# A change to a kernel

A Trainium2 kernel in raw Bass. Each change is traced through the code before it is run; then its result is given, and at the end why.

## The inputs

From the reference program:

~~~python
D_MODEL = 1024
BATCH = 1
SEQ = 128
DEPTH = 2
DEC_BATCH = 1
DEC_SEQ = 512
PAST_LEN = 128
GRID_W = 64
N_HEADS = 8
N_KV = 2
HEAD_DIM = 64
GQA = N_HEADS // N_KV
WINDOW = 128
BLOCK = 128
ATT_SCALE = HEAD_DIM ** -0.5
ROPE_BASE = 10000.0
ROPE_PAIRS = HEAD_DIM // 4
DN_HEADS = 4
DK = 128
DV = 128
DN_CONV = 5
CHUNK = 64
N_DIR = 2
ATT_Q = N_HEADS * HEAD_DIM
ATT_KV = N_KV * HEAD_DIM
DN_QK = DN_HEADS * DK
DN_V = DN_HEADS * DV
DN_CONV_CH = 2 * DN_QK + DN_V
MIX_WIDTH = ATT_Q + DN_V
IN_DIM = ATT_Q + 2 * ATT_KV + DN_CONV_CH + DN_V + 2 * N_DIR * DN_HEADS
SPLIT_POINTS = (ATT_Q, ATT_Q + ATT_KV, ATT_Q + 2 * ATT_KV, ATT_Q + 2 * ATT_KV + DN_CONV_CH,
                ATT_Q + 2 * ATT_KV + DN_CONV_CH + DN_V,
                ATT_Q + 2 * ATT_KV + DN_CONV_CH + DN_V + N_DIR * DN_HEADS)
N_EXPERTS = 16
N_GROUPS = 4
EXPERTS_PER_GROUP = N_EXPERTS // N_GROUPS
TOP_K = 2
D_FF = 512
EPS = 1e-6
kernel_name = "hybrid_swa_gdn_grouped_moe_diffusion_step"
~~~

The reference program's inputs, by name, type and shape:

~~~text
x_prompt: float32 [1, 128, 1024]
x_sample: float32 [1, 512, 1024]
cache_k: float32 [1, 2, 128, 2, 64]
cache_v: float32 [1, 2, 128, 2, 64]
state_dn: float32 [1, 2, 2, 4, 128, 128]
c: float32 [1, 1024]
c_ctx: float32 [1024]
w_ada: float32 [2, 1024, 6144]
b_ada: float32 [2, 6144]
norm_attn: float32 [2, 1024]
norm_ffn: float32 [2, 1024]
w_in: float32 [2, 1024, 2832]
conv_w: float32 [2, 5, 1536]
a_log: float32 [2, 2, 4]
dt_bias: float32 [2, 2, 4]
q_norm: float32 [2, 64]
k_norm: float32 [2, 64]
sink: float32 [2, 8]
o_norm: float32 [2, 128]
w_out: float32 [2, 1024, 1024]
router_w: float32 [1024, 16]
router_bias: float32 [16]
w_gate: float32 [2, 16, 1024, 512]
w_up: float32 [2, 16, 1024, 512]
w_down: float32 [2, 16, 512, 1024]
~~~

## The kernel

This version passes the check below. Parts that the changes do not touch are left out, as marked.

~~~python
from contextlib import ExitStack
import concourse.bass as bass
from concourse import mybir
import math
import numpy as np
ALU = mybir.AluOpType
ACT = mybir.ActivationFunctionType
AX = mybir.AxisListType
F32 = mybir.dt.float32
I32 = mybir.dt.int32
F32R = mybir.dt.float32r
P = 128
D = 1024
KD = D // P
DEPTH = 2
SETUP_LAYERS = (0,)
SEQ, DEC_SEQ, PAST = 128, 512, 128
NT = (SEQ + DEC_SEQ) // P
T = NT * P
GRID_W = 64
NH, NKV, HD = 8, 2, 64
GQA = NH // NKV
NDIR, DH, DK = 2, 4, 128
NCONV = 5
CONV_CH = 3 * DH * DK
CT = CONV_CH // P
ATT_Q, ATT_KV = NH * HD, NKV * HD
DNV = DH * DK
Q0, CONV0 = 0, ATT_Q + 2 * ATT_KV
Z0 = CONV0 + CONV_CH
AB0 = Z0 + DNV
IN_DIM = AB0 + 2 * NDIR * DH
NE, NG, EPG = 16, 4, 4
FF = 512
KF = FF // P
EPS = 1e-6
ATT_SCALE = HD ** -0.5
ROPE_BASE, PAIRS = 10000.0, HD // 4
HB = 64
LEVELS = [2, 4, 8, 16, 32]
BF16 = mybir.dt.bfloat16
PIECES, PIECE = 6, 2048
MAXC = 2 * T // P + NE - 1
ZERO = 256
BIG = 1e30
LINE = 2 + SEQ + 4 + DEC_SEQ + 2
OUTL = LINE - 4
LAT = SEQ + 4
# ... lines 49 to 53 left out
def constants():
# ... lines 55 to 76 left out
    at, cols, out = 0, {}, []
    for name, a in parts.items():
        a = np.asarray(a, np.float32)
        cols[name] = (at, at + a.shape[1])
        at += a.shape[1]
        out.append(a)
    return cols, np.ascontiguousarray(np.concatenate(out, axis=1))
# ... lines 84 to 91 left out
class Phase:
    def __init__(self, nc, ctx, name, l=0):
        self.nc, self.ctx, self.name, self.l, self.sems, self.soft = nc, ctx, name, l, [], []
    def sb(self, name, shape, dt=F32):
        return self.ctx.enter_context(self.nc.sbuf_tensor(f"{self.name}_{name}_{self.l}", shape, dt))
    def sem(self, name):
# ... lines 98 to 110 left out
class Chain:
    def __init__(self, eng, sem):
        self.eng, self.sem, self.n = eng, sem, 0
# ... lines 114 to 121 left out
class Modulation:
    ROUNDS, COLS, STRIP = 3, 2048, 32
    def __init__(self, ph, G, A, l, slots, banks, tag, gains=None, rows=None):
        self.G, self.A, self.l, self.ring, self.slots, self.banks = G, A, l, slots, len(slots), banks
        self.rows = ph.sb(tag + "mod", [P, self.ROUNDS, 512]) if rows is None else rows
        self.bias = ph.sb(tag + "ada_bias", [P, self.ROUNDS, 512])
        self.gains = ph.sb(tag + "gains", [P, 512])[:, :] if gains is None else gains
        self.loaded = [ph.sem(f"{tag}ada_loaded{i}") for i in range(self.slots)]
        self.cleared, self.small_in = ph.sem(tag + "ada_cleared"), ph.sem(tag + "ada_small_in")
        self.item_done, self.row_ready, self.rows_out = (ph.sem(tag + n) for n in ("ada_item", "mod_ready", "mod_out"))
# ... lines 132 to 135 left out
        A, l = self.A, self.l
# ... lines 137 to 150 left out
    def pe_item(self, pe, n):
# ... lines 152 to 156 left out
        for j in range(4):
            at = self.STRIP * j
            mm = pe.matmul(self.G.ps[at:at + self.STRIP, bank, :], self.G.condT[:, k, :], self.ring[slot][:, j * 512:(j + 1) * 512],
                           start=(k == 0), stop=(k == KD - 1))
        mm.then_inc(self.item_done, 1)
# ... lines 162 to 173 left out
    def store(self, eng):
        eng.wait_ge(self.row_ready, self.READY)
        dst = self.A.mod_rows[self.l].rearrange("c (r j n) -> c r j n", j=4, n=512)
        for j in range(4):
            eng.dma_start(dst[:, :, j, :], self.rows[self.STRIP * j:self.STRIP * j + 2, :, :]).then_inc(self.rows_out, 16)
        eng.wait_ge(self.rows_out, 16 * 4)
def setup_phase(nc, A, G, layers):
    with ExitStack() as ctx:
        ph = Phase(nc, ctx, "setup")
# ... lines 183 to 187 left out
        const_in, c_in, x_in = ph.sem("const_in"), ph.sem("c_in"), ph.sem("x_in")
        act_c, pe_c, cond_ready = ph.sem("act_c"), ph.sem("pe_c"), ph.sem("cond_ready")
        NITEM = Modulation.ROUNDS * KD
        blocks = ExitStack()
        block = blocks.enter_context(nc.Block())
        @block.sync
        def _(sp):
# ... lines 195 to 207 left out
        def _(pool):
# ... lines 209 to 211 left out
        def _(act):
# ... lines 213 to 219 left out
        def _(pe):
# ... lines 221 to 228 left out
        def _(dve):
# ... lines 230 to 241 left out
            dve.tensor_copy(G.onesb[:, :], G.c("ones"))
            dve.tensor_copy(G.beforeb[:, :], G.c("before"))
            for d, tri in ((0, "upper"), (1, "lower")):
                dve.tensor_scalar(G.maskb[:, d, :], G.c(tri), 1.0, BIG, ALU.subtract, ALU.mult)
# ... lines 246 to 253 stand in the diff
        self.ss = ph.sb("ss", [P, NT])
        self.lnv = ph.sb("lnv", [P, NT])
        self.rstd = ph.sb("rstd", [P, NT])
        self.mod_in, self.sq, self.lns, self.rs = (ph.sem(n) for n in ("mod_in", "sq_done", "ln_done", "rstd_ready"))
        self.scaled, self.h_ready = ph.sem("h_scaled"), ph.sem("h_ready")
        self.turned, self.act_took, self.dve_took = ph.sem("h_turned"), ph.sem("act_took"), ph.sem("dve_took")
    def load(self, eng):
        base = self.which * 3 * D
        eng.dma_start(self.shift[:, :, :], self.A.mod_rows[self.l][:, base:base + D].partition_broadcast(P)).then_inc(self.mod_in, 16)
        eng.dma_start(self.scale[:, :, :], self.A.mod_rows[self.l][:, base + D:base + 2 * D].partition_broadcast(P)).then_inc(self.mod_in, 16)
    def act_stats(self, act):
        G = self.G
        for t in range(NT):
            if t:
                act.wait_ge(self.sq, t)
            act.activation(self.junk, G.x[:, t, :], ACT.Square, accum_out=self.ss[:, t:t + 1]).then_inc(self.sq, 1)
        act.wait_ge(self.sq, NT)
        act.activation(self.lnv[:, :], self.ss[:, :], ACT.Ln, bias=G.eps[:, :], scale=1.0 / D).then_inc(self.lns, 1)
# ... lines 272 to 280 stand in the diff
            dve.wait_ge(self.rs, 1)
            dve.wait_ge(self.mod_in, 32)
        if t >= self.nrow:
            dve.wait_ge(self.turned, 2 * (t - self.nrow) + 2)
        dve.scalar_tensor_tensor(out=self.rows[:, b, :], in0=G.x[:, t, :], scalar=self.rstd[:, t:t + 1],
                                 in1=self.scale[:, c, :], op0=ALU.mult, op1=ALU.mult).then_inc(self.scaled, 1)
        dve.wait_ge(self.scaled, t + 1)
        dve.tensor_tensor(self.rows[:, b, :], self.rows[:, b, :], self.shift[:, c, :], ALU.add).then_inc(self.h_ready, 1)
        if t:
            self.dve_take(dve, t - 1)
# ... lines 291 to 304 stand in the diff
                tr = pe.transpose(self.G.ps[:, 2 * (t % 2) + half, k * P:(k + 1) * P],
                                  self.rows[:, t % self.nrow, at:at + P], self.G.c("ident"))
            tr.then_inc(self.turned, 1)
def projection_phase(nc, l, A, G, M):
    QKH = NH + NKV
# ... lines 310 to 316 stand in the diff
            at[0] += math.prod(shape)
# ... lines 318 to 325 stand in the diff
        xa, lo, hi, nb, lnb = (ph.sb(n, [P, NT, NDIR * DH]) for n in ("xa", "lo", "hi", "nb", "lnb"))
        shift, scale = flat(ada.shift), flat(ada.scale)
        sq = shift[:, 0:2 * OUTL].rearrange("p (a n) -> p a n", a=2)
# ... lines 329 to 339 stand in the diff
            return G.qkv[:, t, 0:QKH * HD].rearrange("p (h d) -> p h d", d=HD)
        NTURN = 2 * NT + 1
        def take_turn(op, eng, n, sem, **kw):
            eng.wait_ge(s_["turn_p"], n + 1)
            bank = G.ps[:, 4 + n % 4, :]
            if n < NT:
                ins = op(M.qT[:, :, n * P:(n + 1) * P], bank.rearrange("p (k n) -> p k n", k=4), **kw)
            else:
# ... lines 348 to 365 stand in the diff
                        sp.dma_start(gain[:, NH:, :], A.k_norm[l:l + 1, :].unsqueeze(1).to_broadcast([P, NKV, HD])).then_inc(s_["small_in"], 16)
                        sp.dma_start(dtb[:, :], A.dt_bias[l:l + 1].rearrange("a d h -> a (d h)").to_broadcast([P, NDIR * DH])).then_inc(s_["small_in"], 16)
                        sp.dma_start(alog[:, :], A.a_log[l:l + 1].rearrange("a d h -> a (d h)").to_broadcast([P, NDIR * DH])).then_inc(s_["small_in"], 16)
                        sp.dma_start(kctx[:, :], A.cache_k[0, l:l + 1].rearrange("a s k d -> (a s) (k d)")).then_inc(s_["ctx_in"], 16)
                sp.wait_ge(s_["k_rows"], 1)
                sp.dma_start(A.new_k[0, l:l + 1].rearrange("a s k d -> (a s) (k d)"), G.qkv[:, 0, ATT_Q:ATT_Q + ATT_KV]).then_inc(s_["kv_out"], 16)
                sp.dma_start(A.new_v[0, l:l + 1].rearrange("a s k d -> (a s) (k d)"), G.qkv[:, 0, ATT_Q + ATT_KV:]).then_inc(s_["kv_out"], 16)
                sp.wait_ge(s_["kv_out"], 32)
# ... lines 374 to 413 stand in the diff
                pe.wait_ge(s_["ctx_in"], 16)
                for n in range(NTURN):
                    if n >= 4:
                        pe.wait_ge(s_["turn_v" if n % 2 else "turn_a"], (n - 4) // 2 + 1)
                    bank = G.ps[:, 4 + n % 4, :]
                    if n < NT:
                        for k in range(GQA):
                            tr = pe.transpose(bank[:, k * P:(k + 1) * P], G.qkv[:, n, 2 * k * HD:2 * (k + 1) * HD], G.c("ident"))
                    else:
                        u = n - NT
                        tr = pe.transpose(bank[:, 0:P], kctx[:, :] if u == NT else G.qkv[:, u, ATT_Q:ATT_Q + ATT_KV], G.c("ident"))
# ... lines 425 to 431 stand in the diff
                    for ct in range(2 * t, min(2 * t + 2, NQK)):
                        pe.wait_ge(s_["norm_sq_done"], ct + 1)
                        if ct >= 2:
                            pe.wait_ge(s_["norm_ln_done"], 2 * (ct - 1))
                        for at, n, b in segs:
                            mm = pe.matmul(G.ps[:, 2 * (ct % 2) + b, 0:n], G.c("ones"), sq[:, ct % 2, at:at + n],
# ... lines 438 to 444 stand in the diff
                pe.wait_ge(s_["norm_ln_done"], 2 * NQK)
                for which, sem, taken in ((2, "vt_p", "v_taken"), (1, "kt_p", "k_taken")):
                    for t in range(NT):
                        if which == 1 and t == 0:
# ... lines 449 to 451 left out
                        for h in range(DH):
                            tr = pe.transpose(G.ps[:, 2 * (which - 1) + t % 2, h * P:(h + 1) * P],
                                              G.qkvT[:, which * DH + h, tok0(t):tok0(t) + P], G.c("ident"))
                        tr.then_inc(s_[sem], 1)
            @block.scalar
            def _(act):
# ... lines 458 to 468 stand in the diff
                    act.activation(G.qkvT[:, ct, :], cvs[:, ct % RC, :], ACT.Silu).then_inc(s_["silu_done"], 1)
                def square(ct):
                    if ct >= 2:
                        act.wait_ge(s_["ss_p"], ct - 1)
                    act.activation(sq[:, ct % 2, :], G.qkvT[:, ct, :], ACT.Square).then_inc(s_["norm_sq_done"], 1)
                def unit(ct):
                    act.wait_ge(s_["ss_p"], ct + 1)
                    if ct:
                        act.wait_ge(s_["normed"], ct)
                    for at, n, b in segs:
# ... lines 479 to 489 stand in the diff
                    if t >= 2:
                        act.wait_ge(s_["head_ss"], t - 1)
                    act.activation(sqh[:, t % 2, :], G.qkv[:, t, 0:QKH * HD], ACT.Square).then_inc(s_["head_sq"], 1)
                act.wait_ge(s_["head_ss"], NT + 1)
                act.activation(rs[:, :, :], ss[:, :, :], ACT.Ln).then_inc(s_["head_ln"], 1)
                act.wait_ge(s_["head_ln"], 1)
                act.activation(rs[:, :, :], rs[:, :, :], ACT.Exp, scale=-0.5).then_inc(s_["head_rs"], 1)
                act.wait_ge(s_["pads"], 1)
                for ct in range(CT):
# ... lines 499 to 515 stand in the diff
                act.activation(lo[:, :, :], lo[:, :, :], ACT.Exp).then_inc(s_["e1"], 1)
                act.activation(alog[:, :], alog[:, :], ACT.Exp).then_inc(s_["ea"], 1)
                act.activation(nb[:, :, :], G.ab[:, :, NDIR * DH:], ACT.Exp, scale=-1.0).then_inc(s_["nbexp"], 1)
                act.wait_ge(s_["e1"], 1)
                act.activation(lo[:, :, :], lo[:, :, :], ACT.Ln, bias=1.0).then_inc(s_["l1"], 1)
# ... lines 521 to 527 stand in the diff
                        unit(ct)
                act.wait_ge(s_["gc_read"], 1)
                act.activation(M.ecum[:, :, :, :], M.cum[:, :, :, :], ACT.Exp).then_inc(s_["exps"], 1)
                act.activation(M.dec[:, :, :, :], M.dec[:, :, :, :], ACT.Exp).then_inc(s_["exps"], 1)
                act.activation(M.gtot[:, :, :, :], M.gtot[:, :, :, :], ACT.Exp).then_inc(s_["exps"], 1)
                for t in range(NT):
                    act.wait_ge(s_["vt_p"], t + 1)
                    act.activation(M.vrow[:, t, :], G.ps[:, 2 + t % 2, :], ACT.Copy).then_inc(s_["v_taken"], 1)
            @block.vector
            def _(dve):
                ch = Chain(dve, s_["chain"])
                def conv(ct):
                    dve.wait_ge(s_["chan_taken"], 2 * (ct + 1))
                    if ct >= RC:
                        dve.wait_ge(s_["silu_done"], ct - RC + 1)
                    for i in range(NCONV):
                        w = cwT[:, i * CT + ct:i * CT + ct + 1]
                        src, out = raw[:, ct % RC, i:i + OUTL], cvs[:, ct % RC, :]
                        if i:
                            dve.wait_ge(s_["conv_step"], ct * (NCONV - 1) + i)
                            ins = dve.scalar_tensor_tensor(out=out, in0=src, scalar=w, in1=out, op0=ALU.mult, op1=ALU.add)
                        else:
                            ins = dve.tensor_scalar(out, src, w, None, ALU.mult)
                        ins.then_inc(s_["conv_done" if i == NCONV - 1 else "conv_step"], 1)
                def head_sums():
                    for t in range(NT):
                        dve.wait_ge(s_["head_sq"], t + 1)
                        dve.tensor_reduce(ss[:, t, :], sqh[:, t % 2, :].rearrange("p (h d) -> p h d", d=HD), AX.X, ALU.add)\
                           .then_inc(s_["head_ss"], 1)
                    dve.wait_ge(s_["head_ss"], NT)
                    dve.tensor_scalar(ss[:, :, :], ss[:, :, :], 1.0 / HD, EPS, ALU.mult, ALU.add).then_inc(s_["head_ss"], 1)
                def head_rows(t):
                    if t == 0:
                        dve.wait_ge(s_["head_rs"], 1)
# ... lines 562 to 564 left out
                    if t == 0:
                        ins.then_inc(s_["k_rows"], 1)
                        dve.wait_ge(s_["k_rows"], 1)
                        dve.tensor_copy(ss[:, 0, 0:1], rs[:, 0, 0:1]).then_inc(s_["prepped"], 1)
# ... lines 569 to 571 left out
                    for ax in range(2):
                        x0, x1 = hv[:, :, ax, 0, :], hv[:, :, ax, 1, :]
                        c0 = (t - 1) * 2 * PAIRS + ax * PAIRS
                        cos, sin = (row(G.c(n)[:, c0:c0 + PAIRS], QKH) for n in ("cos", "sin"))
# ... lines 576 to 579 left out
                        dve.tensor_tensor(x0, rt[:, 0], rt[:, 1], ALU.subtract)
                        ins = dve.tensor_tensor(x1, rt[:, 2], rt[:, 3], ALU.add)
                        if ax:
                            ins.then_inc(s_["prepped"], 1)
                            dve.wait_ge(s_["prepped"], t + 1)
                        else:
                            ch.link(ins)
                def normalize(ct):
                    dve.wait_ge(s_["rn_done"], ct + 1)
# ... lines 589 to 594 stand in the diff
                dve.wait_ge(s_["cw_ready"], 1)
                for ct in range(CT):
                    conv(ct)
                    if 1 <= ct <= NT:
# ... lines 599 to 605 stand in the diff
                ch.link(dve.tensor_scalar(lo[:, :, :], xa[:, :, :], 0.0, None, ALU.min))
                dve.tensor_tensor(lo[:, :, :], lo[:, :, :], hi[:, :, :], ALU.subtract).then_inc(s_["x_ready"], 1)
                dve.wait_ge(s_["l1"], 1)
                dve.wait_ge(s_["ea"], 1)
                ch.link(dve.tensor_tensor(hi[:, :, :], hi[:, :, :], lo[:, :, :], ALU.add))
                ch.link(dve.tensor_tensor(hi[:, :, :], hi[:, :, :], row(alog[:, :], NT), ALU.mult))
# ... lines 612 to 614 left out
                for d in range(NDIR):
                    ch.link(dve.tensor_copy(M.beta[:, d, :, :], nb[:, :, d * DH:(d + 1) * DH]))
                    ins = dve.tensor_scalar(M.g[:, d, :, :], hi[:, :, d * DH:(d + 1) * DH], -1.0, None, ALU.mult)
# ... lines 618 to 626 left out
                dve.tensor_tensor(M.dec[:, :, :, :], M.gtot[:, :, :, :], M.cum[:, :, :, :], ALU.subtract).then_inc(s_["gc_read"], 1)
                for d in range(NDIR):
# ... lines 629 to 636 left out
def mixer_phase(nc, l, A, G, M):
# ... lines 638 to 641 left out
    with ExitStack() as ctx:
        ph = Phase(nc, ctx, "mixer", l)
        at_u = [0]
        def carve(*shape):
            at_u[0] += math.prod(shape)
            return G.carve(at_u[0] - math.prod(shape), shape)
        E, QK, YF, z, u2, w, oz, Sg = (carve(2, DH, P) for _ in range(8))
        S, pr, pT = carve(2, NDIR, DH, P), carve(NKV, 512), carve(NKV, 512)
# ... lines 650 to 663 left out
        s_ = {n: ph.sem(n) for n in names}
# ... lines 665 to 678 left out
        flat = lambda a: a.rearrange("p h n -> p (h n)")
        half = lambda b: slice(HB * b, HB * (b + 1))
        bank = lambda b: G.ps[:, b, :].rearrange("p (h n) -> p h n", h=DH)
        blocks = lambda b, c=0: G.ps[:, b, 256 * c:256 * (c + 1)].rearrange("p (h n) -> p h n", h=DH)
        with nc.Block() as block:
            @block.sync
            def _(sp):
# ... lines 686 to 688 left out
                if l == 0:
                    dst = A.y_table.rearrange("(p c) n -> p (c n)", p=P).rearrange("p (m n) -> p m n", n=ZERO)
                    sp.dma_start(dst, G.zero[:, :].unsqueeze(1).to_broadcast([P, MAXC * D // ZERO, ZERO])).then_inc(G.y_zero, 16)
# ... lines 692 to 696 left out
            def _(pool):
# ... lines 698 to 728 left out
            def _(pe):
                def scores(n):
# ... lines 731 to 734 left out
                    for kv in range(NKV):
                        mm = pe.matmul(G.ps[:, 4 + kv, 0:k], q(kv), M.kT[half(kv), own[0] * P:own[0] * P + k],
                                       start=True, stop=(t == 0))
                    if t:
                        for kv in range(NKV):
                            mm = pe.matmul(G.ps[:, 4 + kv, k:k + P], q(kv), M.kT[half(kv), T:T + PAST], start=False,
                                           stop=(run[0] == t and t == NT - 1))
                        masks = [(m, x) for m, x in ((0, t - 1), (1, t + 1)) if x in own]
                        for kv in range(NKV):
                            for m, x in masks:
                                a = run.index(x) * P
                                mm = pe.matmul(G.ps[:, 4 + kv, a:a + P], G.eyeb[:, :], G.maskb[:, m, :], start=False,
# ... lines 747 to 757 left out
                def values(n):
# ... lines 759 to 762 left out
                    for i, x in enumerate(run):
                        for kv in range(NKV):
                            v = (vctx[:, half(kv)] if x == NT else
                                 G.qkv[:, x, ATT_Q + ATT_KV + kv * HD:ATT_Q + ATT_KV + (kv + 1) * HD])
                            mm = pe.matmul(G.ps[half(kv), 6, 0:P], v, pT[:, kv, i * P:(i + 1) * P],
# ... lines 768 to 773 left out
                def four(b, lhsT, rhs, sem):
                    for h in range(DH):
                        mm = pe.matmul(G.ps[:, b, h * P:(h + 1) * P], lhsT(h), rhs(h), start=True, stop=True)
                    mm.then_inc(s_[sem], 1)
                def eight(b, c, lhsT, rhs, sem):
                    for h in range(DH):
                        for r in range(2):
                            mm = pe.matmul(G.ps[half(r), b, 256 * c + h * HB:256 * c + (h + 1) * HB],
                                           lhsT(h)[half(r)], rhs(h)[half(r)], start=True, stop=True)
                    mm.then_inc(s_[sem], 1)
                for s in range(NT):
# ... lines 785 to 829 left out
                    for h in range(DH):
                        for d in range(2):
                            mm = pe.matmul(G.ps[half(1 - d), 2, h * HB:(h + 1) * HB], BtL[half(d), h, :],
# ... lines 833 to 842 left out
                    for h in range(DH):
                        for d in range(2):
                            mm = pe.matmul(G.ps[half(d), 3, h * HB:(h + 1) * HB], T1L[half(1 - d), h, :],
# ... lines 846 to 867 left out
            def _(act):
# ... lines 869 to 919 left out
            def _(dve):
# ... lines 921 to 1021 left out
def tail_phase(nc, l, A, G, M, R):
    with ExitStack() as ctx:
        ph = Phase(nc, ctx, "tail", l)
        KA = ATT_Q // P
        NR = 2 * NT
        BM, BL, BO, NOB, BN, BX = 0, 1, 2, 3, 5, 6
        wo, gate, tmp, gain = (G.carve(a, s) for a, s in ((0, (KD, D)), (KD * D, (2, D)), ((KD + 2) * D, (2, 512)), ((KD + 3) * D, (DK,))))
        rows = M.kv[:, 0:3 * D].rearrange("p (b n) -> p b n", n=D)
        sqb = M.kv[:, 0:NT * DNV].rearrange("p (t n) -> p t n", n=DNV)
        mT, hT = G.qkvT[:, 0:DH, 0:T], G.qkvT[:, DH:DH + KD, 0:T]
        def pool_of(buffer):
            flat, at = buffer, [0]
# ... lines 1034 to 1048 left out
        junk, gains, warm = of_qkv(512), of_qkv(512), ph.sb("warm", [P, 2])
# ... lines 1050 to 1072 left out
        s_ = {n: ph.sem(n) for n in names}
        with nc.Block() as block:
            @block.sync
            def _(sp):
# ... lines 1077 to 1081 left out
                for which in range(2):
                    src = A.mod_rows[l][:, (3 + which) * D:(4 + which) * D].rearrange("c (k p) -> c k p", p=P)
# ... lines 1084 to 1102 left out
            def _(pool):
# ... lines 1104 to 1112 left out
            def _(pe):
# ... lines 1114 to 1136 left out
                def logits(t, h):
                    pe.wait_ge(s_["x_took"], 2 * t + h + 1)
                    out = G.ps[:, BM, 0:NE] if t == NT - 1 else G.ps[:, BL, t * NE:(t + 1) * NE]
                    for k in range(4 * h, 4 * h + 4):
                        mm = pe.matmul(out, hT[:, k, t * P:(t + 1) * P], rwc[:, int(t > 0), k, :], start=(k == 0), stop=(k == KD - 1))
# ... lines 1142 to 1155 left out
                for c in range(2):
                    for k in range(KD):
                        mm = pe.matmul(G.ps[:, BL, c * NE:(c + 1) * NE], mcol[:, c * KD + k:c * KD + k + 1].to_broadcast([P, P]),
# ... lines 1159 to 1183 left out
                for t in range(NT):
                    mm = pe.matmul(G.ps[0:NE, BX + 1, 0:1], sel[:, t, :], G.onesb[:, 0:1], start=(t == 0), stop=(t == NT - 1))
                mm.then_inc(s_["cnt_p"], 1)
                for t in range(NT):
                    for u in range(t + 1):
                        mm = pe.matmul(G.ps[:, BX, t * NE:(t + 1) * NE], (G.onesb if u < t else G.beforeb)[:, :], sel[:, u, :],
# ... lines 1190 to 1197 left out
                for i in range(2 * NT):
                    mm = pe.matmul(G.ps[:, BO, 0:2 * MAXC], onep[:, i, :], tokc[:, i].rearrange("p a c -> p (a c)"),
# ... lines 1200 to 1202 left out
            def _(act):
# ... lines 1204 to 1255 left out
            def _(dve):
# ... lines 1257 to 1392 left out
def expert_phase(nc, l, A, G, R):
    with ExitStack() as ctx:
        ph = Phase(nc, ctx, "expert", l)
        raw = R.raw
        w_hi = ph.sb("w_hi", [P, PIECES, PIECE], F32R)
        w_lo = ph.sb("w_lo", [P, PIECES, PIECE], F32R)
        xg = ph.sb("xg", [P, D])
        x_hi, x_lo = (ph.sb(n, [P, KD * P], F32R) for n in ("x_hi", "x_lo"))
        h_hi, h_lo = (ph.sb(n, [P, KF * P], F32R) for n in ("hid_hi", "hid_lo"))
# ... lines 1402 to 1411 left out
        turned = G.ps[:, 2:4, :].rearrange("p b n -> p (b n)")
# ... lines 1413 to 1424 left out
        with nc.Block() as block:
            @block.sync
            def _(sp):
# ... lines 1428 to 1432 left out
            def _(pool):
# ... lines 1434 to 1447 left out
            def _(pe):
# ... lines 1449 to 1464 left out
                def chunk(e, k, last, final):
                    pe.wait_ge(x_lo_done, k + 1)
                    pe.wait_ge(hid_done, k + 1)
                    for n, done in ((0, g_p), (1, u_p)):
                        for q in range(KD):
# ... lines 1470 to 1473 left out
                            mm = product(G.ps[:, n, :], x_hi[:, at], x_lo[:, at], j, q % 4 * FF, q == 0, q == KD - 1)
# ... lines 1475 to 1486 left out
                    for q in range(KF):
# ... lines 1488 to 1491 left out
                        for h in range(2):
                            mm = product(G.ps[:, 5 + h, :], h_hi[:, at], h_lo[:, at], j, q % 2 * D + h * 512, q == 0, q == KF - 1)
# ... lines 1494 to 1499 left out
            def _(act):
# ... lines 1501 to 1513 left out
                def chunk(e, k, last, final):
# ... lines 1515 to 1541 left out
                    dst = A.y_table.rearrange("(c p) n -> c p n", p=P)[bass.ds(k, 1)].rearrange("a p n -> p (a n)")
# ... lines 1543 to 1548 left out
            def _(dve):
# ... lines 1550 to 1552 left out
                def split(e, j):
                    dve.wait_ge(w_hi_done, e * PIECES + (j + 1))
                    dve.tensor_tensor(w_lo[:, j, :], raw[:, j, :], w_hi[:, j, :].bitcast(F32), ALU.subtract).then_inc(w_lo_done, 1)
# ... lines 1556 to 1561 left out
                def chunk(e, k, last, final):
# ... lines 1563 to 1571 left out
                    dve.tensor_tensor(h_lo[:, :], G.ps[:, 4, :], h_hi[:, :].bitcast(F32), ALU.subtract).then_inc(h_lo_done, 1)
# ... lines 1573 to 1582 left out
def combine_phase(nc, l, A, G, R):
    with ExitStack() as ctx:
        ph = Phase(nc, ctx, "combine", l)
# ... lines 1586 to 1589 left out
        gate_in, first, both, gated, added = (ph.sem(n) for n in ("gate_in", "first", "both", "gated", "added"))
        with nc.Block() as block:
            @block.sync
            def _(sp):
                sp.dma_start(gate[:, :, :], A.mod_rows[l][:, 5 * D:6 * D].partition_broadcast(P)).then_inc(gate_in, 16)
            @block.gpsimd
            def _(pool):
# ... lines 1597 to 1606 left out
            def _(act):
                for t in range(NT):
                    act.wait_ge(got[t % NBUF], 32 * (t // NBUF + 1))
                    act.activation(yy[:, t % NBUF, 0, :], yy[:, t % NBUF, 0, :], ACT.Copy, scale=R.gates[:, 0, t:t + 1]).then_inc(first, 1)
            @block.vector
            def _(dve):
# ... lines 1613 to 1623 left out
def store_phase(nc, A, G):
    with ExitStack() as ctx:
        out = ctx.enter_context(nc.semaphore("x_out"))
        with nc.Block() as block:
            @block.sync
            def _(sp):
# ... lines 1630 to 1634 left out
def build(nc, A, const_cols, n_const, layers=DEPTH):
    with ExitStack() as top:
        def sb(name, shape, dt=F32, ctx=top):
            return ctx.enter_context(nc.sbuf_tensor(name, shape, dt))
        G = Names()
        G.ps = top.enter_context(nc.psum_tensor("ps", [P, 8, 512], F32))
        G.const = sb("consts_sb", [P, n_const])
        G.c = lambda name: G.const[:, const_cols[name][0]:const_cols[name][1]]
        G.x = sb("x_sb", [P, NT, D])
        G.eps, G.lnq = sb("eps", [P, 1]), sb("lnq", [P, 1])
# ... lines 1645 to 1650 stand in the diff
            view = G.raw[:, at:at + math.prod(shape)]
            if len(shape) == 1:
                return view
            return view.rearrange(f"p ({' '.join(names)}) -> p {' '.join(names)}", **dict(zip(names, shape)))
        G.carve = carve
        G.y_zero = top.enter_context(nc.semaphore("y_zero"))
        G.condT = sb("condT", [P, KD, Modulation.STRIP])
        G.const_cols = const_cols
        G.soft = {n: top.enter_context(nc.semaphore(n)) for n in
                  ("gathered", "y_got0", "y_got1", "y_got2")}
        A.mod_rows = [nc.dram_tensor(f"mod_rows{l}", [2, 6 * D], F32, kind="Internal").ap() for l in range(layers)]
        A.h_table = nc.dram_tensor("h_table", [T, D], F32, kind="Internal").ap()
        A.y_table = nc.dram_tensor("y_table", [MAXC * P, D], F32, kind="Internal").ap()
        setup_phase(nc, A, G, SETUP_LAYERS)
        for l in range(layers):
            with ExitStack() as moe:
                R = Names()
                R.slots = sb(f"slots_{l}", [P, 2, NT], I32, ctx=moe)
                R.gates = sb(f"gates_{l}", [P, 2, NT], ctx=moe)
                R.chunks = sb(f"chunks_{l}", [P, NE], I32, ctx=moe)
                R.base = sb(f"chunk_base_{l}", [P, NE + 1], I32, ctx=moe)
                R.last = sb(f"last_chunk_{l}", [P, NE], I32, ctx=moe)
# ... lines 1673 to 1685 stand in the diff
                    M.kT = sb(f"kT_{l}", [P, T + PAST], ctx=mixer)
                    projection_phase(nc, l, A, G, M)
                    M.aT = sb(f"attT_{l}", [P, GQA, T], ctx=mixer)
                    M.o = sb(f"o_{l}", [P, NT, DNV], ctx=mixer)
# ... lines 1690 to 1697 left out
_OUTS = [("y_prompt", (1, SEQ, D)), ("y_sample", (1, DEC_SEQ, D)), ("new_k", (1, DEPTH, SEQ, NKV, HD)),
         ("new_v", (1, DEPTH, SEQ, NKV, HD)), ("new_state", (1, DEPTH, NDIR, DH, DK, DK))]
def kernel(**inputs):
# ... lines 1701 to 1703 left out
    cols, consts = constants()
    arrays, args = {}, {}
    for name in _INS:
        a = np.ascontiguousarray(inputs[name])
        arrays["in_" + name] = a
        args[name] = nc.dram_tensor("in_" + name, a.shape, mybir.dt.from_np(a.dtype), kind="ExternalInput").ap()
    arrays["in_consts"] = consts
    args["consts"] = nc.dram_tensor("in_consts", consts.shape, F32, kind="ExternalInput").ap()
    for name, shape in _OUTS:
        args[name] = nc.dram_tensor("out_" + name, shape, F32, kind="ExternalOutput").ap()
    A = Names()
    (A.x_prompt, A.x_sample, A.cache_k, A.cache_v, A.state_dn, A.c, A.c_ctx, A.w_ada, A.b_ada, A.norm_attn, A.norm_ffn,
     A.w_in, A.conv_w, A.a_log, A.dt_bias, A.q_norm, A.k_norm, A.sink, A.o_norm, A.w_out, A.router_w, A.router_bias,
     A.w_gate, A.w_up, A.w_down) = [args[name] for name in _INS]
    A.consts = args["consts"]
    A.y_prompt, A.y_sample, A.new_k, A.new_v, A.new_state = [args[name] for name, _ in _OUTS]
    build(nc, A, cols, consts.shape[1])
    r = run_bass_kernel_spmd(nc, [arrays], core_ids=[0])
    return tuple(r.results[0]["out_" + name] for name, _ in _OUTS)
~~~

## The check

Each version is built for the chip and then run in the instruction-level simulator with its race detector on. The run must end, and the outputs must be finite and agree with the reference within bounds. A version can fail by a data race, a semaphore race, a deadlock, NaN or inf, wrong values, a read of memory that it has not written, or a refusal by the build. The simulator fills memory that was never written with NaN and refuses most reads of bytes that still belong to an earlier tile.

## Change 1, to the kernel above

~~~diff
--- before.py
+++ after.py
@@ -246,8 +246,8 @@
         blocks.close()
         ph.close()
 class Adaln:
-    def __init__(self, ph, G, A, l, which, hT, rows, junk):
-        self.ph, self.G, self.A, self.l, self.which, self.hT = ph, G, A, l, which, hT
+    def __init__(self, ph, G, A, l, which, hi_of, lo_of, rows, junk):
+        self.ph, self.G, self.A, self.l, self.which, self.hi_of, self.lo_of = ph, G, A, l, which, hi_of, lo_of
         self.shift = ph.sb("shift", [P, 2, D])
         self.scale = ph.sb("scale", [P, 2, D])
         self.rows, self.nrow, self.junk = rows, rows.shape[1], junk
@@ -272,9 +272,11 @@
         act.wait_ge(self.lns, 1)
         act.activation(self.rstd[:, :], self.lnv[:, :], ACT.Exp, scale=-0.5).then_inc(self.rs, 1)
     def act_take(self, act, t):
-        act.wait_ge(self.turned, 2 * t + 1)
-        act.activation(self.hT[:, 0:4, t * P:(t + 1) * P], self.G.ps[:, 2 * (t % 2), :].rearrange("p (k n) -> p k n", k=4),
-                       ACT.Copy).then_inc(self.act_took, 1)
+        for half in range(2):
+            act.wait_ge(self.turned, 2 * t + half + 1)
+            act.activation(self.hi_of(t, half), self.turned_half(t, half), ACT.Copy).then_inc(self.act_took, 1)
+    def turned_half(self, t, half):
+        return self.G.ps[:, 2 * (t % 2) + half, :].rearrange("p (k n) -> p k n", k=4)
     def dve_tile(self, dve, t):
         G, c, b = self.G, int(t > 0), t % self.nrow
         if t == 0:
@@ -291,14 +293,14 @@
         if t == NT - 1:
             self.dve_take(dve, t)
     def dve_take(self, dve, t):
-        dve.wait_ge(self.turned, 2 * t + 2)
-        dve.tensor_copy(self.hT[:, 4:8, t * P:(t + 1) * P],
-                        self.G.ps[:, 2 * (t % 2) + 1, :].rearrange("p (k n) -> p k n", k=4)).then_inc(self.dve_took, 1)
+        for half in range(2):
+            dve.wait_ge(self.act_took, 2 * t + half + 1)
+            dve.tensor_tensor(self.lo_of(t, half), self.turned_half(t, half), self.hi_of(t, half).bitcast(F32),
+                              ALU.subtract).then_inc(self.dve_took, 1)
     def pe_tile(self, pe, t):
         pe.wait_ge(self.h_ready, t + 1)
         if t >= 2:
-            pe.wait_ge(self.act_took, t - 1)
-            pe.wait_ge(self.dve_took, t - 1)
+            pe.wait_ge(self.dve_took, 2 * (t - 1))
         for half in range(2):
             for k in range(4):
                 at = (4 * half + k) * P
@@ -310,7 +312,16 @@
     NQK = 2 * DH
     with ExitStack() as ctx:
         ph = Phase(nc, ctx, "projection", l)
-        hT = ph.sb("hT", [P, KD, T])
+        h_hi = ph.sb("hT_hi", [P, KD, T], F32R)
+        KH = KD // 2
+        flat = lambda a: a[:, :, :].rearrange("p a b -> p (a b)")
+        lo_halves = [a.rearrange("p (t k n) -> p t k n", t=NT, k=KH) for a in (flat(G.z_r), M.kv_r[:, 0:NT * DNV])]
+        def lo_of(t, half):
+            return lo_halves[half][:, t, :, :]
+        def hi_of(t, half):
+            return h_hi[:, KH * half:KH * (half + 1), t * P:(t + 1) * P]
+        def h_low(k, a, b):
+            return lo_halves[k // KH][:, a:b, k % KH, :]
         RS, RC = 2, 2
         at = [0]
         def carve(*shape):
@@ -318,8 +329,8 @@
             return G.carve(at[0] - math.prod(shape), shape)
         ring, raw, cvs, gain = carve(RS, KD, 512), carve(RC, LINE), carve(RC, OUTL), carve(QKH, HD)
         kctx, cwr = carve(ATT_KV), carve(P)[0:NCONV * CT, :]
-        flat = lambda a: a[:, :, :].rearrange("p a b -> p (a b)")
-        ada = Adaln(ph, G, A, l, 0, hT, flat(G.z)[:, 0:2 * D].rearrange("p (a n) -> p a n", a=2), flat(cvs)[:, 0:D])
+        spare = M.kv[:, NT * DNV:2 * NT * DNV]
+        ada = Adaln(ph, G, A, l, 0, hi_of, lo_of, spare[:, 0:2 * D].rearrange("p (a n) -> p a n", a=2), flat(cvs)[:, 0:D])
         cwT = ph.sb("cwT", [P, NCONV * CT])
         ss, rs = ph.sb("qk_ss", [P, NT, QKH]), ph.sb("qk_rs", [P, NT, QKH])
         dtb, alog = ph.sb("dt_bias", [P, NDIR * DH]), ph.sb("a_log", [P, NDIR * DH])
@@ -329,11 +340,14 @@
         sqh = shift[:, 0:2 * QKH * HD].rearrange("p (a n) -> p a n", a=2)
         rn = scale[:, 0:OUTL]
         rt = scale[:, OUTL:OUTL + 4 * QKH * PAIRS].rearrange("p (a h n) -> p a h n", a=4, h=QKH)
-        QG, KVG, C0G, ABG, ZG = 0, 1, 2, 5, 6
-        groups = [(Q0, 512), (ATT_Q, 256)] + [(CONV0 + 512 * n, 512) for n in range(3)] + [(AB0, 16), (Z0, 512)]
+        QG, KVG, C0G, ZG = 0, 1, 2, 5
+        NAB = 2 * NDIR * DH
+        groups = [[(Q0, 512)], [(ATT_Q, 2 * ATT_KV), (AB0, NAB)]] + [[(CONV0 + 512 * n, 512)] for n in range(3)] + [[(Z0, 512)]]
+        width = [sum(n for _, n in g) for g in groups]
+        landed = [16 * sum(len(groups[o]) for o in range(g % RS, g + 1, RS)) for g in range(len(groups))]
         loaded = [ph.sem(f"in_loaded{i}") for i in range(RS)]
         names = ("cw_in small_in ctx_in cw_turned cw_ready pads chan chan_taken conv_step conv_done silu_done rowp row_taken "
-                 "chain head_sq head_ss head_ln head_rs k_rows prepped kv_out turn_p turn_a turn_v norm_sq_done ss_p norm_ln_done "
+                 "w_hi w_lo q_lo chain head_sq head_ss head_ln head_rs k_rows prepped kv_out turn_p turn_a turn_v norm_sq_done ss_p norm_ln_done "
                  "rn_done normed x_ready e1 l1 ea nbexp lnb g_ready gc_p gc_read exps kt_p vt_p k_taken v_taken").split()
         s_ = {n: ph.sem(n) for n in names}
         def heads_of(t):
@@ -348,18 +362,45 @@
                 ins = op(M.kT[:, (n - NT) * P:(n - NT + 1) * P], bank[:, 0:P], **kw)
             ins.then_inc(s_[sem], 1)
         segs = [(0, SEQ, 1), (LAT, DEC_SEQ, 0)]
+        BC = 136
+        hold = G.qkvT_r[:, :, :].rearrange("p c n -> p (c n)")
+        q_hi = hold[:, 0:KD * 512].rearrange("p (k n) -> p k n", k=KD)
+        kv_hi = hold[:, KD * 512:KD * (512 + 2 * BC)].rearrange("p (k n) -> p k n", k=KD)
+        c_hi = M.kv_r[:, NT * DNV:NT * DNV + 2 * KD * P].rearrange("p (a k n) -> p a k n", a=2, k=KD)
+        ring_r = G.raw_r[:, 0:RS * KD * 512].rearrange("p (s k n) -> p s k n", s=RS, k=KD)
+        def high_of(g):
+            return {QG: q_hi, KVG: kv_hi, ZG: ring_r[:, 0]}[g]
+        blocks = [(QG, slice(P * b, P * (b + 1))) for b in range(4)] + [(KVG, slice(BC * b, BC * (b + 1))) for b in range(2)]
+        QB, KVB = 4, 2
+        CB0, ZB0 = len(blocks), len(blocks) + CT
+        blocks += [(C0G + ct // 4, slice(ct % 4 * P, (ct % 4 + 1) * P)) for ct in range(CT)]
+        blocks += [(ZG, slice(P * b, P * (b + 1))) for b in range(4)]
+        def raw_block(n, of=ring):
+            g, cols = blocks[n]
+            return of[:, g % RS, :, cols]
+        def high_block(n):
+            g, cols = blocks[n]
+            return c_hi[:, (n - CB0) % 2] if CB0 <= n < ZB0 else high_of(g)[:, :, cols]
+        def low_block(eng, n, sem):
+            eng.wait_ge(s_["w_hi"], n + 1)
+            eng.tensor_tensor(raw_block(n, ring_r), raw_block(n), high_block(n).bitcast(F32), ALU.subtract).then_inc(s_[sem], 1)
+        by_dve = (2, 3)
+        lows = [n for n in range(len(blocks)) if n not in by_dve]
         with nc.Block() as block:
             @block.sync
             def _(sp):
                 src = A.w_in[l:l + 1].rearrange("a (k p) n -> p (a k) n", p=P)
                 ada.load(sp)
-                for g, (c0, n) in enumerate(groups):
+                for g, slices in enumerate(groups):
                     if g >= RS:
                         if g - RS < C0G:
                             sp.wait_ge(s_["rowp"], NT * (g - RS + 1))
-                        elif g - RS < ABG:
+                        else:
                             sp.wait_ge(s_["chan"], 4 * (g - RS - C0G + 1))
-                    sp.dma_start(ring[:, g % RS, :, 0:n], src[:, :, c0:c0 + n]).then_inc(loaded[g % RS], 16)
+                    at = 0
+                    for c0, n in slices:
+                        sp.dma_start(ring[:, g % RS, :, at:at + n], src[:, :, c0:c0 + n]).then_inc(loaded[g % RS], 16)
+                        at += n
                     if g == 1:
                         sp.dma_start(cwr[:, :], A.conv_w[l:l + 1].rearrange("a i (c p) -> (a i c) p", p=P)).then_inc(s_["cw_in"], 16)
                         sp.dma_start(gain[:, 0:NH, :], A.q_norm[l:l + 1, :].unsqueeze(1).to_broadcast([P, NH, HD])).then_inc(s_["small_in"], 16)
@@ -374,40 +415,51 @@
             @block.gpsimd
             def _(pool):
                 pool.memset(raw[:, :, :], 0.0).then_inc(s_["pads"], 1)
+                for n in lows:
+                    low_block(pool, n, "w_lo")
             @block.tensor
             def _(pe):
                 def rows(g, tiles):
-                    r0 = {QG: 0, KVG: NT, ABG: 2 * NT, ZG: 3 * NT}[g]
+                    r0 = {QG: 0, KVG: NT, ZG: 2 * NT}[g]
                     for t in tiles:
                         r = r0 + t
                         if t == 0:
-                            pe.wait_ge(loaded[g % RS], 16 * (g // RS + 1))
+                            pe.wait_ge(s_["w_lo"], lows.index({QG: 1, KVG: CB0 - 1, ZG: len(blocks) - 1}[g]) + 1)
+                            pe.wait_ge(s_["q_lo"], len(by_dve))
                         if r >= 4:
                             pe.wait_ge(s_["row_taken"], r - 3)
+                        out, n = G.ps[:, 4 + r % 4, 0:width[g]], width[g]
                         for k in range(KD):
-                            mm = pe.matmul(G.ps[:, 4 + r % 4, 0:groups[g][1]], hT[:, k, t * P:(t + 1) * P],
-                                           ring[:, g % RS, k, 0:groups[g][1]], start=(k == 0), stop=(k == KD - 1))
+                            hi, lo = h_hi[:, k, t * P:(t + 1) * P], h_low(k, t, t + 1)[:, 0, :]
+                            w_hi, w_lo = high_of(g)[:, k, 0:n], ring_r[:, g % RS, k, 0:n]
+                            pe.matmul(out, hi, w_hi, start=(k == 0), stop=False)
+                            pe.matmul(out, hi, w_lo, start=False, stop=False)
+                            mm = pe.matmul(out, lo, w_hi, start=False, stop=(k == KD - 1))
                         mm.then_inc(s_["rowp"], 1)
+                ada.pe_tile(pe, 0)
                 for t in range(NT):
-                    ada.pe_tile(pe, t)
-                pe.wait_ge(ada.act_took, NT)
-                pe.wait_ge(ada.dve_took, NT)
-                rows(QG, range(NT))
+                    if t + 1 < NT:
+                        ada.pe_tile(pe, t + 1)
+                    pe.wait_ge(ada.dve_took, 2 * (t + 1))
+                    rows(QG, [t])
                 rows(KVG, range(NT))
                 pe.wait_ge(s_["cw_in"], 16)
                 pe.wait_ge(s_["row_taken"], 2 * NT)
                 pe.transpose(G.ps[:, 7, 0:NCONV * CT], cwr[:, :], G.c("ident")[0:NCONV * CT, 0:NCONV * CT]).then_inc(s_["cw_turned"], 1)
                 for ct in range(CT):
                     g = C0G + ct // 4
-                    if ct % 4 == 0:
-                        pe.wait_ge(loaded[g % RS], 16 * (g // RS + 1))
+                    pe.wait_ge(s_["w_lo"], lows.index(CB0 + ct) + 1)
                     if ct >= 2:
                         pe.wait_ge(s_["chan_taken"], 2 * (ct - 1))
-                    w = lambda k: ring[:, g % RS, k, (ct % 4) * P:(ct % 4 + 1) * P]
+                    w_hi, w_lo = high_block(CB0 + ct), raw_block(CB0 + ct, ring_r)
+                    outs = [(G.ps[:, 2 * (ct % 2) + b, 0:(until - t) * P], t, until) for b, t, until in ((0, 0, 2), (1, 2, NT))]
                     for k in range(KD):
-                        pe.matmul(G.ps[:, 2 * (ct % 2), :], w(k), hT[:, k, P:T], start=(k == 0), stop=(k == KD - 1))
-                    for k in range(KD):
-                        mm = pe.matmul(G.ps[:, 2 * (ct % 2) + 1, 0:P], w(k), hT[:, k, 0:P], start=(k == 0), stop=(k == KD - 1))
+                        for out, t, until in outs:
+                            pe.matmul(out, w_hi[:, k, :], h_hi[:, k, t * P:until * P], start=(k == 0), stop=False)
+                        for out, t, until in outs:
+                            pe.matmul(out, w_hi[:, k, :], h_low(k, t, until), start=False, stop=False)
+                        for out, t, until in outs:
+                            mm = pe.matmul(out, w_lo[:, k, :], h_hi[:, k, t * P:until * P], start=False, stop=(k == KD - 1))
                     mm.then_inc(s_["chan"], 1)
                 pe.wait_ge(s_["cw_ready"], 1)
                 pe.wait_ge(s_["prepped"], NT)
@@ -425,7 +477,6 @@
                     tr.then_inc(s_["turn_p"], 1)
                 pe.wait_ge(s_["turn_a"], (NTURN + 1) // 2)
                 pe.wait_ge(s_["turn_v"], NTURN // 2)
-                rows(ABG, range(NT))
                 pe.wait_ge(s_["chan_taken"], 2 * CT)
                 for t in range(NT):
                     rows(ZG, [t])
@@ -438,7 +489,7 @@
                                            start=True, stop=True)
                         mm.then_inc(s_["ss_p"], 1)
                 pe.wait_ge(s_["g_ready"], 1)
-                pe.wait_ge(s_["row_taken"], 4 * NT)
+                pe.wait_ge(s_["row_taken"], 3 * NT)
                 for d, tri in ((0, "upper"), (1, "lower")):
                     pe.matmul(G.ps[:, 4, d * 20:(d + 1) * 20], G.c(tri), M.g[:, d, :, :], start=True, stop=True)
                 pe.matmul(G.ps[:, 5, 0:40], G.c("ones"), M.g[:, :, :, :], start=True, stop=True).then_inc(s_["gc_p"], 1)
@@ -458,11 +509,13 @@
                 def take_row(r):
                     g, t = r // NT, r % NT
                     act.wait_ge(s_["rowp"], r + 1)
-                    dst = [G.qkv[:, t, 0:ATT_Q], G.qkv[:, t, ATT_Q:], G.ab[:, t, :], G.z[:, t, :]][g]
+                    dst = [G.qkv[:, t, 0:ATT_Q], G.qkv[:, t, ATT_Q:], G.z[:, t, :]][g]
                     src = G.ps[:, 4 + r % 4, 0:dst.shape[1]]
                     if g == 0:
                         dst = dst.rearrange("p (j g d) -> p g j d", g=NKV, j=GQA)
                         src = src.rearrange("p (g j d) -> p g j d", g=NKV, j=GQA)
+                    if g == 1:
+                        act.activation(G.ab[:, t, :], G.ps[:, 4 + r % 4, 2 * ATT_KV:2 * ATT_KV + NAB], ACT.Copy)
                     act.activation(dst, src, ACT.Copy).then_inc(s_["row_taken"], 1)
                 def silu(ct):
                     act.wait_ge(s_["conv_done"], ct + 1)
@@ -479,11 +532,29 @@
                         act.activation(rn[:, at:at + n], G.ps[:, 2 * (ct % 2) + b, 0:n], ACT.Ln, bias=G.eps[:, :]).then_inc(s_["norm_ln_done"], 1)
                     act.wait_ge(s_["norm_ln_done"], 2 * ct + 2)
                     act.activation(rn, rn, ACT.Exp, scale=-0.5, bias=G.lnq[:, :] if ct < DH else 0.0).then_inc(s_["rn_done"], 1)
+                def high(n):
+                    g = blocks[n][0]
+                    act.wait_ge(loaded[g % RS], landed[g])
+                    if CB0 + 2 <= n < ZB0:
+                        act.wait_ge(s_["chan"], n - CB0 - 1)
+                    elif n >= ZB0:
+                        act.wait_ge(s_["chan"], CT - 4 + (n - ZB0) + 1)
+                    act.activation(high_block(n), raw_block(n), ACT.Copy).then_inc(s_["w_hi"], 1)
                 ada.act_stats(act)
+                ada.act_take(act, 0)
+                for n in range(QB):
+                    high(n)
                 for t in range(NT):
-                    ada.act_take(act, t)
-                for r in range(2 * NT):
+                    if t + 1 < NT:
+                        ada.act_take(act, t + 1)
+                    if t == 2:
+                        for n in range(QB, QB + KVB):
+                            high(n)
+                    take_row(t)
+                for r in range(NT, 2 * NT):
                     take_row(r)
+                    if r >= 2 * NT - 2:
+                        high(CB0 + r - (2 * NT - 2))
                 act.wait_ge(s_["row_taken"], 2 * NT)
                 act.wait_ge(ada.h_ready, NT)
                 for t in range(NT):
@@ -499,17 +570,20 @@
                     act.wait_ge(s_["chan"], ct + 1)
                     if ct >= RC:
                         act.wait_ge(s_["conv_done"], ct - RC + 1)
-                    act.activation(raw[:, ct % RC, 2 + LAT:2 + LAT + DEC_SEQ], G.ps[:, 2 * (ct % 2), :], ACT.Copy)\
+                    b = 2 * (ct % 2)
+                    act.activation(raw[:, ct % RC, 2:2 + SEQ], G.ps[:, b, 0:P], ACT.Copy)
+                    act.activation(raw[:, ct % RC, 2 + LAT:2 + LAT + P], G.ps[:, b, P:2 * P], ACT.Copy).then_inc(s_["chan_taken"], 1)
+                    act.activation(raw[:, ct % RC, 2 + LAT + P:2 + LAT + DEC_SEQ], G.ps[:, b + 1, 0:(NT - 2) * P], ACT.Copy)\
                        .then_inc(s_["chan_taken"], 1)
-                    act.activation(raw[:, ct % RC, 2:2 + SEQ], G.ps[:, 2 * (ct % 2) + 1, 0:P], ACT.Copy)\
-                       .then_inc(s_["chan_taken"], 1)
+                    if ct + 2 < CT:
+                        high(CB0 + ct + 2)
+                    for b in {CT - 3: (0, 1), CT - 2: (2,), CT - 1: (3,)}.get(ct, ()):
+                        high(ZB0 + b)
                     if ct:
                         silu(ct - 1)
                 for n in range(0, NTURN, 2):
                     take_turn(act.activation, act, n, "turn_a", func=ACT.Copy)
                 silu(CT - 1)
-                for r in range(2 * NT, 3 * NT):
-                    take_row(r)
                 act.wait_ge(s_["silu_done"], CT)
                 square(0)
                 act.wait_ge(s_["x_ready"], 1)
@@ -521,7 +595,7 @@
                 act.wait_ge(s_["nbexp"], 1)
                 act.activation(lnb[:, :, :], nb[:, :, :], ACT.Ln, bias=1.0).then_inc(s_["lnb"], 1)
                 for t in range(NT):
-                    take_row(3 * NT + t)
+                    take_row(2 * NT + t)
                     for ct in range(2 * t, min(2 * t + 2, NQK)):
                         if ct + 1 < NQK:
                             square(ct + 1)
@@ -589,6 +663,9 @@
                     dve.tensor_tensor(G.qkvT[:, ct, :], G.qkvT[:, ct, :], rn, ALU.mult).then_inc(s_["normed"], 1)
                 for t in range(NT):
                     ada.dve_tile(dve, t)
+                    if t == 0:
+                        for n in by_dve:
+                            low_block(dve, n, "q_lo")
                 head_sums()
                 dve.wait_ge(s_["cw_turned"], 1)
                 dve.tensor_copy(cwT[:, :], G.ps[:, 7, 0:NCONV * CT]).then_inc(s_["cw_ready"], 1)
@@ -599,7 +676,7 @@
                         head_rows(ct - 1)
                 for n in range(1, NTURN, 2):
                     take_turn(dve.tensor_copy, dve, n, "turn_v")
-                dve.wait_ge(s_["row_taken"], 3 * NT)
+                dve.wait_ge(s_["row_taken"], 2 * NT)
                 ch.link(dve.memset(rn, 0.0))
                 ch.link(dve.tensor_tensor(xa[:, :, :], G.ab[:, :, 0:NDIR * DH], row(dtb[:, :], NT), ALU.add))
                 ch.link(dve.tensor_scalar(hi[:, :, :], xa[:, :, :], 0.0, None, ALU.max))
@@ -1645,6 +1722,10 @@
         G.zero = sb("zero", [P, ZERO])
         G.eyeb, G.maskb = sb("eye_bf", [P, P], BF16), sb("mask_bf", [P, 2, P], BF16)
         G.onesb, G.beforeb = sb("ones_bf", [P, P], BF16), sb("before_bf", [P, P], BF16)
+        def rounded(name, shape):
+            with nc.sbuf_tensor(name, shape, F32R) as t:
+                return t
+        G.raw_r = rounded("shared_r", [P, PIECES * PIECE])
         G.raw = sb("shared", [P, PIECES * PIECE])
         def carve(at, shape):
             names = "abcd"[:len(shape)]
@@ -1673,13 +1754,16 @@
                 R.idx = sb(f"slot_tokens_{l}", [P, MAXC], I32, ctx=moe)
                 R.raw = G.carve(0, (PIECES, PIECE))
                 with ExitStack() as mixer:
+                    G.qkvT_r = rounded(f"qkvT_r{l}", [P, CT, OUTL])
                     G.qkvT = sb(f"qkvT_{l}", [P, CT, OUTL], ctx=mixer)
                     G.qkv = sb(f"qkv_{l}", [P, NT, ATT_Q + 2 * ATT_KV], ctx=mixer)
+                    G.z_r = rounded(f"z_r{l}", [P, NT, DNV])
                     G.z = sb(f"z_{l}", [P, NT, DNV], ctx=mixer)
                     G.ab = sb(f"ab_{l}", [P, NT, 2 * NDIR * DH], ctx=mixer)
                     M = Names()
                     M.g, M.beta, M.cum, M.gtot, M.dec, M.ecum, M.bias = (
                         sb(f"dn_{n}_{l}", [P, NDIR, NT, DH], ctx=mixer) for n in ("g", "beta", "cum", "gtot", "dec", "ecum", "bias"))
+                    M.kv_r = rounded(f"kvrows_r{l}", [P, 2 * NT * DNV])
                     M.kv = sb(f"kvrows_{l}", [P, 2 * NT * DNV], ctx=mixer)
                     M.krow, M.vrow = (M.kv[:, a * NT * DNV:(a + 1) * NT * DNV].rearrange("p (t n) -> p t n", n=DNV) for a in range(2))
                     M.qT = sb(f"qT_{l}", [P, GQA, T], ctx=mixer)
~~~

### Trace

1. The diff, in order.
- `Adaln.__init__`: `hT` becomes `hi_of`, `lo_of`.
- `act_take`: two halves, both by ACT, each incrementing `act_took`. `dve_take`: two PSUM-minus-high subtractions, each incrementing `dve_took`. `pe_tile`: one wait, `dve_took >= 2*(t-1)`.
- Projection setup: `h_hi` F32R [P,8,640]; low halves in `G.z_r` and `M.kv_r[:, 0:2560]`; `ada.rows` moves to `M.kv[:, 2560:4608]`.
- Groups: seven become six; the 16 AB columns join KV. New `landed`, `width`, and semaphores `w_hi`, `w_lo`, `q_lo`.
- Block table of 22 blocks, with `q_hi`, `kv_hi` in qkvT bytes, `c_hi` in kv bytes, Z high in ring slot 0.
- SP load waits; Pool low blocks; PE three-product matmuls and new tile split; ACT `high`, interleaving and drains; DVE blocks 2 and 3; waits 4*NT and 3*NT lowered.
- `build`: `rounded` makes F32R twins of `shared`, `qkvT`, `z`, `kvrows`.

2. Twins. `rounded` opens an F32R tensor, closes it and returns it; the next `sb` has the same shape and 4-byte size each time (`shared_r`/`shared`, `qkvT_r`/`qkvT`, `z_r`/`z`, `kvrows_r`/`kvrows`). With a scoped allocator both take the same address. Does any code rely on the alias? Yes: raw ring in F32, low part in F32R over it. Each F32R byte read by PE is written through the F32R name, by ACT Copy or ALU subtract, so even the reads by name have a writer. No lasting space is added, and `h_hi` equals old `hT`, 20480 bytes.

3. Sizes. `q_hi` 8*512=4096, `kv_hi` 8*272=2176, total 6272 of 12*644=7728. `c_hi` 2560+2048=4608 of 5120. `lo_halves`: 5*4*128=2560 each. The carve total is 8192+1296+1288+640+128+128=11672 of 12288. All fit.

4. Adaln start. ACT: `act_take(act, 0)` waits `turned` 1, 2; PE issues `pe_tile(0)` first, after `h_ready` 1. DVE after tile 0 waits `w_hi` 3 and 4. Could that hold ACT? ACT reaches `high(0..3)` needing only `act_take(0)` and `loaded[0] >= 16`, neither needing DVE tile 1. Closed. Then DVE tile 1 gives `h_ready` 2, and `dve_take(0)` waits `act_took` 1, 2. PE: tile 1, `dve_took >= 2`, row 0. Middle: `pe_tile(2)` waits `dve_took >= 2`, freeing banks 0 and 1 from both readers, since DVE waited for ACT. Last: `dve_tile(4)` waits `turned >= 6` (tile 2), `pe_tile(4)` waits `dve_took >= 6`, produced in `dve_tile(3)`. Row 4 waits `row_taken >= 1`; ACT took row 0 at its t=0. No cycle.

5. PSUM in the same stage. DVE reads bank 2*(t%2)+half only after ACT's increment for that half; ACT then reads the other half's bank. PE writes the other pair, or rows in 4..7. No two engines meet on a bank. Each subtraction has one PSUM input and one SBUF input, legal for VectorE by the Trainium skill's PSUM page.

6. Load counts. `landed` = 16, 32, 32, 48, 48, 64. Slot 1: KV two DMAs (32), C1 48, Z 64. Can a later DMA fill an earlier count? Group 3 is issued at `rowp >= 10`, after PE consumed KV; group 2 at `rowp >= 5`; group 4 at `chan >= 4`; group 5 at `chan >= 8`. Each wait demands the full total of issued DMAs in that slot, so partial increments cannot satisfy it, the warning of the DMA page.

7. Order of `w_hi`. ACT issues 0..3, then 4, 5 at t=2, then 6 and 7 at r=8, 9, then 8..17 at ct=0..9, 18, 19 at ct=9, 20 at ct=10, 21 at ct=11. The sequence is monotone, so `w_hi >= n+1` means block n. `lows` is [0,1,4,...,21]: Q waits 2 plus `q_lo` 2; KV waits 4; channel ct waits lows.index(6+ct)+1 = 5+ct; Z waits 20, the length. Only Pool increments `w_lo`, only DVE `q_lo`.

8. `c_hi` against `ada.rows`. The same bytes. ACT writes block 6 after `take_row(8)`, i.e. `rowp >= 9`; the PE transposes of rows precede that matmul, and matmuls complete in program order by the tensor page. DVE's last write preceded `h_ready`, which PE waited for. Closed. Slot reuse: block 8 waits `chan >= 1`; `chan` implies Pool's read too, since PE waited for `w_lo`. Block 17 waits `chan >= 10`, ct 9 having used the same slot 1. Correct.

9. Z high. Block b goes to ring slot 0 columns 128b, holding ct 8+b low weights. The wait is `chan >= CT-4+b+1` = 9+b, exactly that ct. At ct=9 ACT asks 9 and 10, already met; ct=10 asks 11; ct=11 asks 12, met. Z raw lies in slot 1 (5%2), issued at `chan >= 8`, after ct 7 used slot 1.

10. Channel loop liveness. PE ct=2 waits `w_lo` 7 and `chan_taken >= 2`; ACT at ct=0 drains (2 increments), then `high(8)` at once. ct=6 asks for group 4, issued at `chan >= 4`. ct=11 needs block 17, made at ct=9. No cycle. PSUM: banks 2*(ct%2) and +1 hold 256 and 384 columns in separate banks, each group's first product with `start=(k == 0)`, so no start clears another's bits.

11. Drain mapping. Bank b: 0:128 to raw[2:130], 128:256 to raw[134:262]; next bank 384 columns to raw[262:646]. Lengths agree. The first copy has no increment; the next, later on ACT's strict FIFO queue, increments, and conv waits for 2*(ct+1). Does FIFO entitle it to completion order? The skill states strict FIFO for ACT; moreover two further increments must follow before conv, the last well behind the first copy. `G.ab` rests likewise on the row copy behind it, and DVE reads it only after `row_taken >= 10`, many instructions later.

12. Low tiles against `G.z`. PE row 10+t reads `z_r[:, t]` only; ACT writes `G.z[:, t, :]` after `rowp >= 11+t`. Later tiles are untouched. `krow` covers low half 1, whose last reader is Z row 4, ahead of every `kt_p` transpose on PE. `vrow` comes after `vt_p`; `c_hi` is dead. `silu(0)` overwrites `q_hi` after `chan >= 2`, past all Q and KV rows.

13. Row counts. Q 0..4, KV 5..9, Z 10..14; `take_row(2*NT+t)` picks list entry 2, `G.z`. PE waits 3*NT before banks 4, 5. The AB rows and their 3*NT wait left together; DVE's 2*NT covers `ab`, and ACT itself waited `row_taken` 2*NT before its Exp of `ab`. Z rows use banks after `turn_a` and `turn_v` totals. Lines 449 to 451 are left out; nothing printed makes them depend on row counts.

14. Pool legality. `tensor_tensor` on SBUF only, in place with identical patterns, no PSUM. Cores use their own partitions and consecutive blocks are disjoint. PE operands of the three-product matmuls are F32R on both sides; the 3-D moving `h_low` against a 2-D output has the shape kind of `M.g[:, d, :, :]`. High plus low with three products keeps near-fp32 accuracy.

15. Weighing. Every reuse has a covering count. The riskiest access is Z high into ring slot 0 while channel low weights live there, closed by `act.wait_ge(s_["chan"], CT - 4 + (n - ZB0) + 1)`; what remains is the builder's treatment of the closed twins. The forecast is a pass.

Verdict before the run: it passes the check (chance of passing: 82 in 100).

### Result

The version passed the check. It also gave the right result on a Trainium2 chip.

## Why change 1 passed

A near version failed with a data race:

~~~text
RaceCondition: Single-core race (core 0)
READ(shared) without proper synchronization with prior op WRITE(shared_r) which is Pool instruction #24, but this READ is only synchronized with Pool instructions through #22.
Prior Instruction I-367 :  PL TensorTensor wait:S[projection_w_hi_0]>=18 out=[dt.float32r@shared_r_set+384:[[12288, 128], [512, 8], [1, 128]]] in=[dt.float32@shared_set+384:[[12288, 128], [512, 8], [1, 128]], dt.float32@kvrows_r0_set+3584:[[5120, 128], [1, 1024]]] op=AluOpType.subtract  update:S[projection_w_lo_0]++1
[cut]
~~~

From that version to this one:

~~~diff
--- before.py
+++ after.py
@@ -578,6 +578,6 @@
                     if ct + 2 < CT:
                         high(CB0 + ct + 2)
-                    if ct >= CT - 4:
-                        high(ZB0 + ct - (CT - 4))
+                    for b in {CT - 3: (0, 1), CT - 2: (2,), CT - 1: (3,)}.get(ct, ()):
+                        high(ZB0 + b)
                     if ct:
                         silu(ct - 1)
~~~

The weakest place is the one counter `w_hi`. `low_block` waits with `eng.wait_ge(s_["w_hi"], n + 1)`, which means block n only if ACT issues `high` in block order. This rule comes from the code.

Here `high(CB0 + ct + 2)` makes 16 at ct=8 and 17 at ct=9. The line `for b in {CT - 3: (0, 1), CT - 2: (2,), CT - 1: (3,)}.get(ct, ())` then makes 18 and 19 at ct=9, 20 at ct=10 and 21 at ct=11.

The near version's `if ct >= CT - 4` issued block 18 at ct=8, so the 18th increment belonged to block 18 and block 17 got the 19th. Pool's subtraction for block 17 could start before ACT's high copy of that block.

The message shows that subtraction: `wait:S[projection_w_hi_0]>=18`, output at `shared_r` +384 (block 17's columns in slot 0), and input at `kvrows` +3584 (2560 + 1024, the second half of `c_hi`). The unordered READ is likely ACT's `high(17)` reading its raw weights. Its `chan >= 10` reaches Pool only through block 15, two low blocks before block 17, matching #22 against #24.

The trace in hindsight. The forecast was right. Step 7 decided it: it lists the `high` calls in issue order and finds that `w_hi >= n+1` means block n. Step 15 ranks another access as riskiest, the Z high over channel low weights, and closes it with the `chan` wait. That wait is sound, but the differing lines do not touch it, and it did not protect the near version. The doubt in step 15 about the closed twins is settled by the run: the build and the simulator accepted them. Step 11 rests the count-free copies on ACT's FIFO queue. The simulator accepted them, and the chip result was right, which proves no completion order. Step 13 leaves lines 449 to 451 unseen.

To carry over. When several call sites feed one counting semaphore and the consumer waits for index + 1, write out the producer's issue order across all sites, above all where a new class of block is interleaved before the previous class has ended.
